# A change to a kernel

A Trainium2 kernel in Tile. Each change is traced through the code before it is run; then its result is given, and at the end why.

## The inputs

From the reference program:

~~~python
D_MODEL = 1024
BATCH = 1
SEQ = 512
DEPTH = 2
S5_WIDTH = D_MODEL // 2
S5_GROUP = 16
S5_GROUPS = S5_WIDTH // S5_GROUP
S5_STATE = 64
DT_MIN = 1e-3
DT_MAX = 1e-1
SB_WIDTH = D_MODEL - S5_WIDTH
SB_HEAD_DIM = 64
SB_HEADS = SB_WIDTH // SB_HEAD_DIM
SB_BLOCK = 128
EVEN_IN = S5_WIDTH + 3 * SB_WIDTH
CONV_WIDTH = D_MODEL
CONV_SIZE = 31
FFN_HIDDEN = 4 * D_MODEL
N_EVEN = (DEPTH + 1) // 2
N_ODD = DEPTH // 2
DEEPNORM_ALPHA = (2 * DEPTH) ** 0.25
DEEPNORM_BETA = (8 * DEPTH) ** -0.25
LN_EPS = 1e-5
kernel_name = "s5_stickbreak_conformer_deepnorm_hybrid"
~~~

The reference program's inputs, by name, type and shape:

~~~text
x: float32 [1, 512, 1024]
ln1_g: float32 [2, 1024]
ln1_b: float32 [2, 1024]
ln2_g: float32 [2, 1024]
ln2_b: float32 [2, 1024]
ffn_w1: float32 [2, 1024, 4096]
ffn_b1: float32 [2, 4096]
ffn_w2: float32 [2, 4096, 1024]
ffn_b2: float32 [2, 1024]
mix_w_in: float32 [1, 1024, 2048]
mix_b_in: float32 [1, 2048]
s5_lambda_re: float32 [1, 32, 64]
s5_lambda_im: float32 [1, 32, 64]
s5_log_dt: float32 [1, 32]
s5_b_re: float32 [1, 32, 64, 16]
s5_b_im: float32 [1, 32, 64, 16]
s5_c_re: float32 [1, 32, 16, 64]
s5_c_im: float32 [1, 32, 16, 64]
s5_d: float32 [1, 512]
s5_w_glu: float32 [1, 512, 1024]
s5_b_glu: float32 [1, 1024]
mix_w_out: float32 [1, 1024, 1024]
mix_b_out: float32 [1, 1024]
conv_w_pw1: float32 [1, 1024, 2048]
conv_b_pw1: float32 [1, 2048]
conv_w_dw: float32 [1, 31, 1024]
conv_b_dw: float32 [1, 1024]
conv_ln_g: float32 [1, 1024]
conv_ln_b: float32 [1, 1024]
conv_w_pw2: float32 [1, 1024, 1024]
conv_b_pw2: float32 [1, 1024]
~~~

## The kernel

This version passes the check below.

~~~python
import math
from contextlib import ExitStack
import concourse.bass as bass
import concourse.tile as tile
from concourse import mybir
from concourse.masks import make_identity
from concourse._compat import with_exitstack
F32 = mybir.dt.float32
F32R = mybir.dt.float32r
I32 = mybir.dt.int32
AF = mybir.ActivationFunctionType
ALU = mybir.AluOpType
PSUM = bass.MemoryType.PSUM
P = 128
T = 512
H = 256
D = 1024
KT = D // P
ALPHA = 4.0 ** 0.25
EPS = 1e-5
MAGIC = 12582912.0
LOG2E = 1.4426950408889634
LN2HI = 0.693359375
LN2LO = -2.12194440e-4
INV2PI = 0.15915494309189535
C1 = 6.28125
C2 = 0.0019350051879882812
C3 = 3.0199159819e-07
TWOPI = 6.2831850
GELU_C = 0.7978845608028654
GELU_A = 0.044715
CONV = 31
PE_TAPS = 8
FFN_BLOCKS = (8, 8, 8, 4, 4)
class Weights:
    def __init__(self, tc, ahead):
        self.tc, self.nc, self.ahead = tc, tc.nc, ahead
        self.slots, self.units, self.raw = [], [], None
        self.done, self.got, self.chunk, self.ready = 0, 0, {}, {}
    def add_slots(self, pool, n):
        self.slots += [(pool, len(self.slots) + i) for i in range(n)]
    def prep_to(self, n):
        with self.tc.high_priority():
            self._prep(n)
    def _prep(self, n):
        nc = self.nc
        while self.done < min(n, len(self.units)):
            key, src, nk, ncol, off, width = self.units[self.done]
            if key not in self.chunk:
                raw = self.raw.tile([P, nk, width], F32, tag="raw", name=f"raw{self.done}", bufs=2)
                nc.sync.dma_start(raw, src)
                self.chunk[key] = raw
            raw = self.chunk[key][:, :, off : off + ncol]
            pool, s = self.slots[self.done % len(self.slots)]
            hi = pool.tile([P, nk, ncol], F32R, tag=f"whi{s}", name=f"whi{self.done}", bufs=1)
            lo = pool.tile([P, nk, ncol], F32R, tag=f"wlo{s}", name=f"wlo{self.done}", bufs=1)
            nc.scalar.copy(hi, raw)
            nc.vector.tensor_sub(lo, raw, hi.bitcast(F32))
            self.ready[self.done] = (hi, lo)
            self.done += 1
    def next(self):
        self.prep_to(self.got + 1 + self.ahead)
        r = self.ready.pop(self.got)
        self.got += 1
        return r
def units_of(name, w, k0, nk, cols, width):
    ncol = 1024 // nk
    out = []
    for c in cols:
        base = c // width * width
        src = w[k0 * P : (k0 + nk) * P, base : base + width].rearrange("(k p) n -> p k n", p=P)
        out.append(((name, k0, base), src, nk, ncol, c - base, width))
    return out
SET = {AF.Sin: "trig_and_small", AF.Exp: "natural_log_exp_and_others", AF.Ln: "natural_log_exp_and_others",
       AF.Tanh: "sigmoid_and_others", AF.Sigmoid: "sigmoid_and_others", AF.Silu: "silu_and_others"}
NOSYNC = mybir.DependencyInfo(mybir.DependencyClass.NoSync, mybir.DependencyReason.DATA)
class Act:
    def __init__(self, tc):
        self.tc, self.nc, self.cur, self.load, self.run = tc, tc.nc, None, None, []
    def __call__(self, out, in_, func, **kw):
        want = SET.get(func)
        if want is None:
            return self.nc.scalar.activation(out, in_, func, **kw)
        if want != self.cur:
            load = self.nc.scalar.preload_act_table_set(want).ins
            for name in self.run:
                self.tc.add_manual_dep(load, name, NOSYNC, reason="table set")
            self.cur, self.load, self.run = want, load, []
        ins = self.nc.scalar.activation(out, in_, func, **kw).ins
        self.tc.add_manual_dep(ins, self.load.name, NOSYNC, reason="table set")
        self.run.append(ins.name)
@with_exitstack
def kernel_body(ctx: ExitStack, tc: tile.TileContext, a: dict, out: bass.AP):
    nc = tc.nc
    act = Act(tc)
    V, S, G, PE = nc.vector, nc.scalar, nc.gpsimd, nc.tensor
    cst = ctx.enter_context(tc.tile_pool(name="cst", bufs=1))
    pgp = ctx.enter_context(tc.tile_pool(name="pgp", bufs=1))
    def const(shape, name, dt=F32):
        return cst.tile(shape, dt, tag=name, name=name)
    def page(name, dt=F32R):
        return pgp.tile([P, T], dt, tag="pg", name=name, bufs=24)
    X = [const([P, T], f"X{j}") for j in range(KT)]
    ident = const([P, P], "ident")
    make_identity(nc, ident)
    cf = const([P, P], "cf")
    ones = const([P, P], "ones", F32R)
    negs = const([P, P], "negs", F32R)
    tri = const([P, P], "tri", F32R)
    V.memset(cf, 1.0 / D)
    V.tensor_copy(ones, cf)
    V.memset(cf, -1.0)
    V.tensor_copy(negs, cf)
    G.affine_select(cf, cf, pattern=[[-1, P]], compare_op=ALU.is_ge, fill=0.0, base=0, channel_multiplier=1)
    V.tensor_copy(tri, cf)
    cb = const([P, 2], "cb")
    V.memset(cb[:, 0:1], EPS)
    V.memset(cb[:, 1:2], math.pi / 2)
    eps_c, hpi_c = cb[:, 0:1], cb[:, 1:2]
    vecs = ["mix_b_in", "s5_b_glu", "mix_b_out", "ln1_g", "ln1_b", "ln2_g", "ln2_b", "ffn_b1", "ffn_b2",
            "conv_b_pw1", "conv_b_dw", "conv_ln_g", "conv_ln_b", "conv_b_pw2"]
    vrow, nrow = {}, 0
    for n in vecs:
        vrow[n] = nrow
        nrow += a[n].shape[0] * a[n].shape[1] // P
    PV = const([P, nrow], "PV")
    bq8 = const([P, 4], "bq8")
    wdw = const([P, KT, CONV], "wdw")
    def pv(n, i):
        return PV[:, vrow[n] + i : vrow[n] + i + 1]
    def split(hi, lo, src, eng=None):
        S.copy(hi, src)
        (eng or V).tensor_sub(lo, src, hi.bitcast(F32))
    def gemm(ps, w, ksl, xs, c0, c1, start=True, stop=True):
        hi, lo = w
        n = len(xs)
        for k in range(n):
            xh, xl = xs[k]
            for i, (u, v) in enumerate(((hi, xh), (hi, xl), (lo, xh))):
                PE.matmul(ps[:, c0:c1], u[:, k, ksl], v[:, c0:c1],
                          start=start and k == 0 and i == 0, stop=stop and k == n - 1 and i == 2)
    wpool = ctx.enter_context(tc.tile_pool(name="mw", bufs=1))
    mix = ExitStack()
    mps = mix.enter_context(tc.tile_pool(name="mps", bufs=2, space=PSUM))
    att = mix.enter_context(tc.tile_pool(name="att", bufs=2))
    s5 = mix.enter_context(tc.tile_pool(name="s5", bufs=1))
    w_in, w_glu, w_out = a["mix_w_in"][0], a["s5_w_glu"][0], a["mix_w_out"][0]
    units = units_of("u", w_in, 0, 8, range(0, 512, 128), 128)
    for p in range(4):
        for s in range(1, 4):
            units += units_of("qkv", w_in, 0, 8, [512 * s + 128 * p], 128)
    for j in range(2):
        units += units_of("glu", w_glu, 0, 4, [256 * j], 256)
        units += units_of("glu", w_glu, 0, 4, [512 + 256 * j], 256)
    units += units_of("mo", w_out, 0, 4, range(0, D, 256), 256)
    def psum(tag, name, bufs):
        return mps.tile([P, T], F32, tag=tag, name=name, bufs=bufs)
    def mm(name):
        return psum("mm", name, 2)
    def zz(name):
        return psum("z", name, 3)
    def s5ps(name):
        return psum("s5", name, 2)
    nat = s5.tile([96, P], F32, tag="nat", name="nat")
    V.memset(nat, 0.0)
    S.dma_start(nat[0:16, :], a["s5_lambda_re"][0].rearrange("(r g) n -> r (g n)", g=2))
    S.dma_start(nat[16:32, :], a["s5_lambda_im"][0].rearrange("(r g) n -> r (g n)", g=2))
    nsm = s5.tile([96, 34], F32, tag="nsm", name="nsm")
    S.dma_start(nsm[32:48, 0:2], a["s5_log_dt"][0].rearrange("(r g) -> r g", g=2))
    S.dma_start(nsm[64:80, 0:32], a["s5_d"][0].rearrange("(r f) -> r f", f=32))
    V.tensor_copy(nat[32:48].rearrange("r (g n) -> r g n", g=2), nsm[32:48, 0:2].unsqueeze(2).broadcast_to([16, 2, 64]))
    V.tensor_copy(nat[64:80].rearrange("r (t f) -> r t f", t=4), nsm[64:80, 0:32].unsqueeze(1).broadcast_to([16, 4, 32]))
    Braw = s5.tile([P, 2, 16, 16], F32, tag="Braw", name="Braw")
    Craw = [s5.tile([P, 4, P], F32, tag="sp", name=f"Craw{i}", bufs=6) for i in range(2)]
    for i, n in enumerate(("re", "im")):
        S.dma_start(Braw[:, i], a[f"s5_b_{n}"][0].rearrange("(r g) n q -> (g n) r q", g=2))
        csrc = a[f"s5_c_{n}"][0].rearrange("(i g) p n -> (g p) i n", i=4)
        for h in range(2):
            S.dma_start(Craw[i][:, :, h * 64 : (h + 1) * 64], csrc)
    xin = []
    with tc.high_priority():
        for j in range(KT):
            xt = att.tile([P, 4, P], F32, tag="spt" if j % 2 else "wt", name=f"xin{j}", bufs=3)
            nc.sync.dma_start(xt, a["x"][0][:, P * j : P * (j + 1)].rearrange("(b p) f -> p b f", p=P))
            xin.append(xt)
    W = Weights(tc, 2)
    W.add_slots(wpool, 3)
    W.raw, W.units = s5, units
    W.prep_to(2)
    rows = s5.tile([P, 2, P], F32, tag="sp", name="rows", bufs=6)
    V.memset(rows, 0.0)
    for n in vecs:
        src = a[n].rearrange("a (r f) -> (a r) f", f=P)
        r0, m = vrow[n], a[n].shape[0] * a[n].shape[1] // P
        done = 0
        while done < m:
            half, at = divmod(r0 + done, P)
            c = min(m - done, P - at)
            S.dma_start(rows[at : at + c, half, :], src[done : done + c])
            done += c
    parp = zz("parp")
    PE.transpose(parp[:, :96], nat, ident[:96, :96])
    par = s5.tile([P, 96], F32, tag="par", name="par")
    V.tensor_copy(par, parp[:, :96])
    xs = []
    for j in range(KT):
        ps = (mm if j % 2 else s5ps)(f"xT{j}")
        for b in range(4):
            PE.transpose(ps[:, b * P : (b + 1) * P], xin[j][:, b, :], ident)
        xh, xl = page(f"x0h{j}"), page(f"x0l{j}")
        split(xh, xl, ps)
        S.mul(X[j], ps, ALPHA)
        xs.append((xh, xl))
    LR, LI, LDT, DD = par[:, 0:16], par[:, 16:32], par[:, 32:48], par[:, 64:80]
    Cd = s5.tile([P, 2, 16, 16], F32, tag="Cd", name="Cd")
    for i in range(2):
        cp = zz(f"cp{i}")
        for b in range(4):
            PE.transpose(cp[:, b * P : (b + 1) * P], Craw[i][:, b, :], ident)
        cv = cp.rearrange("p (r g q) -> p r g q", g=2, q=16)
        for h in range(2):
            hp = slice(h * 64, h * 64 + 64)
            V.tensor_copy(Cd[hp, i], cv[hp, :, h, :])
    cnt = [0]
    def small(w=16, dt=F32):
        cnt[0] += 1
        return s5.tile([P, w], dt, tag=f"sm{cnt[0]}", name=f"sm{cnt[0]}")
    def ts(o, x, s1, s2, op0, op1):
        V.tensor_scalar(o, x, s1, s2, op0=op0, op1=op1)
        return o
    def tt(o, x, y, op):
        V.tensor_tensor(o, x, y, op=op)
        return o
    def stt(o, x, s, y, op0, op1):
        V.scalar_tensor_tensor(o, x, s, y, op0=op0, op1=op1)
        return o
    def exps(x):
        xc = ts(small(), x, -87.0, 88.0, ALU.max, ALU.min)
        k = ts(small(), xc, LOG2E, MAGIC, ALU.mult, ALU.add)
        ts(k, k, MAGIC, None, ALU.subtract, ALU.bypass)
        r = stt(small(), k, -LN2HI, xc, ALU.mult, ALU.add)
        stt(r, k, -LN2LO, r, ALU.mult, ALU.add)
        s = ts(small(), r, 1.0 / math.factorial(8), None, ALU.mult, ALU.bypass)
        for n in range(7, 0, -1):
            stt(s, s, 1.0 / math.factorial(n), r, ALU.add, ALU.mult)
        ki = ts(small(16, I32), k, 127.0, 8388608.0, ALU.add, ALU.mult)
        p2 = ki.bitcast(F32)
        e = stt(small(), s, 1.0, p2, ALU.add, ALU.mult)
        m = tt(small(), s, p2, ALU.mult)
        em1 = stt(small(), p2, -1.0, m, ALU.add, ALU.add)
        return e, em1
    ts(LR, LR, -1e-4, None, ALU.min, ALU.bypass)
    dt, _ = exps(LDT)
    er, em1 = exps(tt(small(), LR, dt, ALU.mult))
    th = tt(small(), LI, dt, ALU.mult)
    kk = ts(small(), th, INV2PI, MAGIC, ALU.mult, ALU.add)
    ts(kk, kk, MAGIC, None, ALU.subtract, ALU.bypass)
    for c in (C1, C2, C3):
        stt(th, kk, -c, th, ALU.mult, ALU.add)
    sn, cs, ab = small(), small(), small()
    act(sn, th, AF.Sin, scale=0.5)
    act(ab, th, AF.Abs)
    act(cs, ab, AF.Sin, bias=hpi_c, scale=-0.5)
    t1 = tt(small(), er, sn, ALU.mult)
    mi = stt(small(), t1, 2.0, cs, ALU.mult, ALU.mult)
    tt(t1, t1, sn, ALU.mult)
    mr = stt(small(), t1, -2.0, em1, ALU.mult, ALU.add)
    d2, t2 = small(), small()
    tt(d2, LR, LR, ALU.mult)
    tt(t2, LI, LI, ALU.mult)
    tt(d2, d2, t2, ALU.add)
    V.reciprocal(d2, d2)
    cr, ci = small(), small()
    tt(cr, mr, LR, ALU.mult)
    tt(t2, mi, LI, ALU.mult)
    tt(cr, cr, t2, ALU.add)
    tt(cr, cr, d2, ALU.mult)
    tt(ci, mi, LR, ALU.mult)
    tt(t2, mr, LI, ALU.mult)
    tt(ci, ci, t2, ALU.subtract)
    tt(ci, ci, d2, ALU.mult)
    PW = s5.tile([P, 2, 5, 16], F32, tag="PW", name="PW")
    V.memset(PW[:, 0, 0, :], 1.0)
    V.memset(PW[:, 1, 0, :], 0.0)
    ts(PW[:, 0, 1, :], mr, 1.0, None, ALU.add, ALU.bypass)
    V.tensor_copy(PW[:, 1, 1, :], mi)
    def cmul(oR, oI, xR, xI, yR, yI, shape):
        m = [s5.tile(shape, F32, tag=f"cm{len(shape)}{i}", name="cm") for i in range(2)]
        tt(m[0], xR, yR, ALU.mult)
        tt(m[1], xI, yI, ALU.mult)
        oR(m[0], m[1])
        tt(m[0], xR, yI, ALU.mult)
        tt(m[1], xI, yR, ALU.mult)
        oI(m[0], m[1])
    def sub_to(o):
        return lambda x, y: tt(o, x, y, ALU.subtract)
    def add_to(o):
        return lambda x, y: tt(o, x, y, ALU.add)
    for k in (2, 3, 4):
        h = 1 if k < 4 else 2
        cmul(sub_to(PW[:, 0, k, :]), add_to(PW[:, 1, k, :]), PW[:, 0, k - h, :], PW[:, 1, k - h, :],
             PW[:, 0, h, :], PW[:, 1, h, :], [P, 16])
    EE = s5.tile([P, 2, 4, 16], F32, tag="EE", name="EE")
    crb, cib = cr.unsqueeze(1).broadcast_to([P, 4, 16]), ci.unsqueeze(1).broadcast_to([P, 4, 16])
    def rev(o, op):
        def f(x, y):
            for k in range(4):
                tt(o[:, 3 - k, :], x[:, k, :], y[:, k, :], op)
        return f
    cmul(rev(EE[:, 0], ALU.subtract), rev(EE[:, 1], ALU.add), PW[:, 0, 0:4, :], PW[:, 1, 0:4, :], crb, cib, [P, 4, 16])
    r4, u4, uh, ul = small(), small(), small(), small()
    tt(r4, er, er, ALU.mult)
    tt(r4, r4, r4, ALU.mult)
    ts(u4, th, 4.0 * INV2PI, None, ALU.mult, ALU.bypass)
    ts(kk, u4, MAGIC, MAGIC, ALU.add, ALU.subtract)
    tt(u4, u4, kk, ALU.subtract)
    ts(uh, u4, 4096.0, MAGIC, ALU.mult, ALU.add)
    ts(uh, uh, MAGIC, 1.0 / 4096.0, ALU.subtract, ALU.mult)
    tt(ul, u4, uh, ALU.subtract)
    cii = s5.tile([P, P], I32, tag="cii", name="cii")
    G.iota(cii, pattern=[[1, P]], base=0, channel_multiplier=0)
    cix = s5.tile([P, P], F32, tag="cix", name="cix")
    V.tensor_copy(cix, cii)
    def q4(x, q):
        return x[:, 4 * q : 4 * q + 4]
    def spage(name, tag="sp", bufs=6):
        return s5.tile([P, 4, P], F32, tag=tag, name=name, bufs=bufs)
    tabs = []
    for q in range(4):
        fa, fb, fr = spage(f"fa{q}"), spage(f"fb{q}"), spage(f"fr{q}")
        cb4 = cix.unsqueeze(1).broadcast_to([P, 4, P])
        V.tensor_tensor(fa, cb4, q4(uh, q).unsqueeze(2).broadcast_to([P, 4, P]), op=ALU.mult)
        V.tensor_tensor(fb, cb4, q4(ul, q).unsqueeze(2).broadcast_to([P, 4, P]), op=ALU.mult)
        ts(fr, fa, MAGIC, MAGIC, ALU.add, ALU.subtract)
        V.tensor_tensor(fa, fa, fr, op=ALU.subtract)
        V.tensor_tensor(fa, fa, fb, op=ALU.add)
        ts(fr, fa, MAGIC, MAGIC, ALU.add, ALU.subtract)
        V.tensor_tensor(fa, fa, fr, op=ALU.subtract)
        tc_, ts_ = spage(f"tc{q}", "tabc", 4), spage(f"ts{q}", "tabs", 4)
        act(ts_, fa, AF.Sin, scale=TWOPI)
        act(fb, fa, AF.Abs)
        act(tc_, fb, AF.Sin, bias=hpi_c, scale=-TWOPI)
        tabs.append((tc_, ts_))
    Gx = s5.tile([P, 2, 4, 4, 2, 16], F32, tag="Gx", name="Gx")
    Cx = s5.tile([P, 2, 4, 5, 2, 16], F32, tag="Cx", name="Cx")
    Tx = s5.tile([P, 4, P], F32, tag="Tx", name="Tx")
    Sx = s5.tile([P, 2, 4, P], F32, tag="Sx", name="Sx")
    for t_ in (Gx, Cx, Tx, Sx):
        V.memset(t_, 0.0)
    U = s5.tile([P, 16, P], F32, tag="U", name="U")
    vv = []
    def halves(o, op, neg=False):
        def f(x, y):
            for h in range(2):
                hp = slice(h * 64, h * 64 + 64)
                dst = o[hp, :, :, h, :]
                if neg:
                    stt(dst, x[hp], -1.0, y[hp], ALU.mult, op)
                else:
                    tt(dst, x[hp], y[hp], op)
        return f
    def s5_quarter(q):
        bR, bI = (q4(Braw[:, i], q).unsqueeze(2).broadcast_to([P, 4, 4, 16]) for i in range(2))
        eR, eI = (EE[:, i, :, 4 * q : 4 * q + 4].rearrange("p t r -> p r t").unsqueeze(3).broadcast_to([P, 4, 4, 16])
                  for i in range(2))
        cmul(halves(Gx[:, 0], ALU.subtract), halves(Gx[:, 1], ALU.add), eR, eI, bR, bI, [P, 4, 4, 16])
        cR, cI = (q4(Cd[:, i], q).unsqueeze(2).broadcast_to([P, 4, 5, 16]) for i in range(2))
        pR, pI = (PW[:, i, :, 4 * q : 4 * q + 4].rearrange("p t r -> p r t").unsqueeze(3).broadcast_to([P, 4, 5, 16])
                  for i in range(2))
        cmul(halves(Cx[:, 0], ALU.subtract), halves(Cx[:, 1], ALU.subtract, True), pR, pI, cR, cI, [P, 4, 5, 16])
        gt = []
        for i in range(2):
            gp = s5ps(f"gp{q}{i}")
            for r in range(4):
                PE.transpose(gp[:, r * P : (r + 1) * P], Gx[:, i, r].rearrange("p t g q -> p (t g q)"), ident)
            g_ = spage(f"gt{q}{i}", f"gt{i}", 1)
            S.copy(g_, gp.rearrange("p (r c) -> p r c", r=4))
            gt.append(g_)
        tp = s5ps(f"tp{q}")
        for r in range(4):
            for t in range(4):
                for i in range(2):
                    PE.matmul(tp[32 * t : 32 * t + 32, r * P + 32 * t : (r + 1) * P],
                              Gx[:, i, r, 3].rearrange("p g q -> p (g q)"),
                              Cx[:, i, r, 0 : 4 - t].rearrange("p t g q -> p (t g q)"),
                              start=i == 0, stop=i == 1, tile_position=(0, 32 * t))
        tpv = tp.rearrange("p (r c) -> p r c", r=4)
        for t in range(4):
            pp = slice(32 * t, 32 * t + 32)
            V.tensor_copy(Tx[pp, :, 32 * t :], tpv[pp, :, 32 * t :])
        co, si = tabs[q]
        vR, vI = s5ps(f"vR{q}"), s5ps(f"vI{q}")
        for r in range(4):
            PE.matmul(vR[:, r * P : (r + 1) * P], gt[0][:, r], U[:, 4 * q + r], start=True, stop=True)
        for r in range(4):
            PE.matmul(vI[:, r * P : (r + 1) * P], gt[1][:, r], U[:, 4 * q + r], start=True, stop=True)
        vRv, vIv = (x.rearrange("p (r c) -> p r c", r=4) for x in (vR, vI))
        m1, m2, m3, m4 = (spage(f"m{k}{q}") for k in range(4))
        tt(m1, vRv, co, ALU.mult)
        tt(m4, vRv, si, ALU.mult)
        tt(m2, vIv, si, ALU.mult)
        tt(m3, vIv, co, ALU.mult)
        G.tensor_tensor(m1, m1, m2, op=ALU.add)
        G.tensor_tensor(m3, m3, m4, op=ALU.subtract)
        for r in range(4):
            rb = r4[:, 4 * q + r : 4 * q + r + 1].broadcast_to([P, P])
            V.tensor_tensor_scan(m2[:, r], rb, m1[:, r], 0.0, op0=ALU.mult, op1=ALU.add)
            V.tensor_tensor_scan(m4[:, r], rb, m3[:, r], 0.0, op0=ALU.mult, op1=ALU.add)
        n1, n2 = spage(f"n1{q}"), spage(f"n2{q}")
        tt(m1, m2, co, ALU.mult)
        G.tensor_tensor(n1, m4, si, op=ALU.mult)
        tt(m3, m4, co, ALU.mult)
        G.tensor_tensor(n2, m2, si, op=ALU.mult)
        tt(Sx[:, 0, :, 1:], m1[:, :, : P - 1], n1[:, :, : P - 1], ALU.subtract)
        tt(Sx[:, 1, :, 1:], m3[:, :, : P - 1], n2[:, :, : P - 1], ALU.add)
        yp = s5ps(f"yp{q}")
        for r in range(4):
            o = yp[:, r * P : (r + 1) * P]
            PE.matmul(o, Tx[:, r], U[:, 4 * q + r], start=True, stop=False)
            for i in range(2):
                PE.matmul(o, Cx[:, i, r, 1:5].rearrange("p t g q -> p (t g q)"), Sx[:, i, r], start=False, stop=i == 1)
        for r in range(4):
            stt(U[:, 4 * q + r], U[:, 4 * q + r], DD[:, 4 * q + r : 4 * q + r + 1], yp[:, r * P : (r + 1) * P], ALU.mult, ALU.add)
        vv.append(U[:, 4 * q : 4 * q + 4])
    def in_proj(tile_i, name):
        w = W.next()
        ps = mm(name)
        gemm(ps, w, slice(0, P), xs, 0, T)
        return ps, pv("mix_b_in", tile_i)
    u0 = mm("u0")
    gemm(u0, W.next(), slice(0, P), xs, 0, T)
    pvp = zz("pvp")
    for i in range(2):
        PE.transpose(pvp[:, i * P : (i + 1) * P], rows[:, i, :], ident)
    V.tensor_copy(PV, pvp[:, :nrow])
    V.tensor_scalar(bq8, PV[:, vrow["mix_b_in"] + 4 : vrow["mix_b_in"] + 8], 0.125, None, op0=ALU.mult)
    Ud = [tc.dram_tile([P, T], F32, name=f"Ud{j}") for j in range(4)]
    for j in range(4):
        ps, b = in_proj(j, f"u{j}") if j else (u0, pv("mix_b_in", 0))
        up = att.tile([P, T], F32, tag="wt", name=f"ue{j}", bufs=3)
        act(up.rearrange("p (t c) -> p c t", t=4), ps.rearrange("p (c t) -> p c t", t=4), AF.Identity, bias=b)
        nc.sync.dma_start(Ud[j], up)
        for t in range(4):
            nc.sync.dma_start(U[32 * t : 32 * t + 32, 4 * j : 4 * j + 4, :],
                              Ud[j].rearrange("(r f) (t c) -> t f r c", r=4, t=4)[t])
    def qkv(p):
        r = []
        for s, n in enumerate("qkv"):
            ps, b = in_proj(4 + 4 * s + p, f"{n}{p}")
            t_ = att.tile([P, T], F32, tag=n, name=f"{n}{p}")
            if s == 0:
                act(t_, ps, AF.Identity, bias=bq8[:, p : p + 1], scale=0.125)
            else:
                act(t_, ps, AF.Identity, bias=b)
            r.append(t_)
        return r
    cat = [None] * KT
    def attention(p, q_, k_, v_):
        vps = zz(f"vt{p}")
        for b in range(4):
            PE.transpose(vps[:, b * P : (b + 1) * P], v_[:, b * P : (b + 1) * P], ident)
        vt = att.tile([P, 4, P], F32, tag="vt", name=f"vt{p}")
        V.tensor_copy(vt, vps.rearrange("p (b c) -> p b c", b=4))
        av = psum("av", f"av{p}", 1)
        for h in range(2):
            R = slice(64 * h, 64 * h + 64)
            sps = {}
            for kb in range(3, -1, -1):
                N, c0, nm = T - P * kb, P * kb, f"{p}{h}{kb}"
                z = zz(f"z{nm}")
                PE.matmul(z[:, :N], k_[R, c0 : c0 + P], q_[R, c0:], start=True, stop=True)
                sp = att.tile([P, T], F32, tag="spt", name=f"sp{nm}", bufs=3)[:, :N]
                act(sp, z[:, :N], AF.Abs)
                act(sp, sp, AF.Exp, scale=-1.0)
                act(sp, sp, AF.Ln, bias=1.0)
                stt(sp, z[:, :N], 0.0, sp, ALU.max, ALU.add)
                G.affine_select(sp[:, :P], sp[:, :P], pattern=[[1, P]], compare_op=ALU.is_gt, fill=0.0,
                                base=0, channel_multiplier=-1)
                hi = att.tile([P, N], F32R, tag=f"sh{kb}", name=f"sh{nm}", bufs=1)
                lo = att.tile([P, N], F32R, tag=f"sl{kb}", name=f"sl{nm}", bufs=1)
                V.tensor_copy(hi, sp)
                V.tensor_sub(lo, sp, hi.bitcast(F32))
                sps[kb] = (hi, lo)
                for k2 in range(3, kb - 1, -1):
                    for i in range(2):
                        PE.matmul(z[:, P * (k2 - kb) : N], tri if k2 == kb else negs, sps[k2][i],
                                  start=False, stop=k2 == kb and i == 1, skip_group_check=True)
                w_ = att.tile([P, T], F32, tag="wt", name=f"w{nm}", bufs=3)[:, :N]
                act(w_, z[:, :N], AF.Exp)
                G.affine_select(w_[:, :P], w_[:, :P], pattern=[[1, P]], compare_op=ALU.is_gt, fill=0.0,
                                base=0, channel_multiplier=-1)
                PE.matmul(av[R, c0:], vt[:, kb, R], w_, start=kb == 3, stop=kb == 0, skip_group_check=True)
        ch, cl = page(f"ch{p}"), page(f"cl{p}")
        split(ch, cl, av)
        cat[4 + p] = (ch, cl)
    ys = []
    def gelu():
        Yd = [tc.dram_tile([P, T], F32, name=f"Yd{j}") for j in range(4)]
        for q in range(4):
            g1 = spage(f"g1{q}")
            act(g1, vv[q], AF.Square)
            ts(g1, g1, GELU_A, 1.0, ALU.mult, ALU.add)
            tt(g1, g1, vv[q], ALU.mult)
            act(g1, g1, AF.Tanh, scale=GELU_C)
            stt(g1, g1, 1.0, vv[q], ALU.add, ALU.mult)
            for t in range(4):
                nc.sync.dma_start(Yd[q].rearrange("(r f) (t c) -> t f r c", r=4, t=4)[t], g1[32 * t : 32 * t + 32])
            yf = att.tile([P, T], F32, tag="wt", name=f"yf{q}", bufs=3)
            nc.sync.dma_start(yf, Yd[q])
            yh, yl = page(f"yh{q}"), page(f"yl{q}")
            act(yh, yf, AF.Copy, scale=0.5)
            stt(yl, yf, 0.5, yh.bitcast(F32), ALU.mult, ALU.subtract)
            ys.append((yh, yl))
    def glu():
        for j in range(2):
            wv, wg = W.next(), W.next()
            for i in range(2):
                m, sl = 2 * j + i, slice(i * P, (i + 1) * P)
                pg_, pv_ = mm(f"gg{m}"), mm(f"gv{m}")
                gemm(pg_, wg, sl, ys, 0, T)
                gemm(pv_, wv, sl, ys, 0, T)
                sg = spage(f"sg{m}").rearrange("p r c -> p (r c)")
                act(sg, pg_, AF.Sigmoid, bias=pv("s5_b_glu", 4 + m))
                o = spage(f"go{m}").rearrange("p r c -> p (r c)")
                stt(sg, pv_, pv("s5_b_glu", m), sg, ALU.add, ALU.mult)
                V.tensor_copy(o.rearrange("p (c t) -> p t c", t=4), sg.rearrange("p (t c) -> p t c", t=4))
                ch, cl = page(f"gh{m}"), page(f"gl{m}")
                split(ch, cl, o)
                cat[m] = (ch, cl)
    h0 = qkv(0)
    s5_quarter(0)
    s5_quarter(1)
    h1 = qkv(1)
    attention(0, *h0)
    s5_quarter(2)
    s5_quarter(3)
    h2 = qkv(2)
    gelu()
    attention(1, *h1)
    h3 = qkv(3)
    attention(2, *h2)
    glu()
    attention(3, *h3)
    def accum(W, nps, xk, name, ncol):
        for j in range(KT):
            if j % (ncol // P) == 0:
                w = W.next()
            ps = nps(f"ac{name}{j}")
            gemm(ps, w, slice((j % (ncol // P)) * P, (j % (ncol // P) + 1) * P), xk, 0, T)
            tt(X[j], X[j], ps, ALU.add)
    accum(W, mm, cat[0:4], "mo", 256)
    mix.close()
    wp2 = ctx.enter_context(tc.tile_pool(name="w2", bufs=1))
    hid = ctx.enter_context(tc.tile_pool(name="hid", bufs=1))
    nps_ = ctx.enter_context(tc.tile_pool(name="nps", bufs=6, space=PSUM))
    sps_ = ctx.enter_context(tc.tile_pool(name="stp", bufs=2, space=PSUM))
    def nps(name):
        return nps_.tile([P, T], F32, tag="n", name=name)
    def stp(name):
        return sps_.tile([P, T], F32, tag="st", name=name)
    PADW = 544
    def hpage(name, dt=F32R, w=T):
        return hid.tile([P, PADW], dt, tag="hid", name=name, bufs=24)[:, :w]
    def tmp2(name, dt=F32):
        return hid.tile([P, T], dt, tag="tmp", name=name, bufs=8)
    units = units_of("mo", w_out, 4, 4, range(0, D, 256), 512)
    for layer in range(2):
        if layer:
            for j in range(0, 1024, 256):
                for i in range(2):
                    units += units_of("pw1", a["conv_w_pw1"][0], 0, 8, [j + 128 * i], 256)
                    units += units_of("pw1", a["conv_w_pw1"][0], 0, 8, [1024 + j + 128 * i], 256)
            units += units_of("pw2", a["conv_w_pw2"][0], 0, 4, range(0, D, 256), 512)
            units += units_of("pw2", a["conv_w_pw2"][0], 4, 4, range(0, D, 256), 512)
        k0 = 0
        for nb in FFN_BLOCKS:
            units += units_of(f"f1{layer}", a["ffn_w1"][layer], 0, 8, range(k0 * P, (k0 + nb) * P, 128), 256)
            units += units_of(f"f2{layer}", a["ffn_w2"][layer], k0, nb, range(0, D, 1024 // nb), 256 if nb == 8 else 512)
            k0 += nb
    W.add_slots(wp2, 3)
    W.raw = wp2
    W.units += units
    def ffn(layer, xs, last):
        k0 = 0
        res = None
        for bi, nb in enumerate(FFN_BLOCKS):
            hs = []
            lead = 4 if bi == 0 else 0
            held = []
            for i in range(lead):
                held.append((W.next(), nps(f"f{layer}{k0 + i}")))
            for c0, c1 in HALVES:
                for w, ps in held:
                    gemm(ps, w, slice(0, P), xs, c0, c1)
            for i in range(nb):
                m = k0 + i
                if i < lead:
                    ps = held[i][1]
                else:
                    w, ps = W.next(), nps(f"f{layer}{m}")
                    gemm(ps, w, slice(0, P), xs, 0, T)
                r = tmp2(f"fr{layer}{m}")
                act(r, ps, AF.Relu, bias=pv("ffn_b1", 32 * layer + m))
                tt(r, r, r, ALU.mult)
                hh, hl = hpage(f"hh{layer}{m}"), hpage(f"hl{layer}{m}")
                split(hh, hl, r)
                hs.append((hh, hl))
            if bi < len(FFN_BLOCKS) - 1:
                accum(W, nps, hs, f"f{layer}{bi}", 1024 // nb)
            else:
                ln = LN(f"f{layer}", tmp2, stp)
                for c0, c1 in tail(W, nps, hs, ln, lambda j: ("ffn_b2", 8 * layer + j)):
                    if res is None and not last:
                        res = new_x(f"xf{layer}")
                    ln_to_x(ln, c0, c1, lambda j: ("ln2_g", 8 * layer + j), lambda j: ("ln2_b", 8 * layer + j), res,
                            keep=not last)
                    if last:
                        write_out(c0, c1)
            k0 += nb
        return res
    def write_out(c0, c1):
        for b in range(c0 // P, c1 // P):
            for f in range(2):
                ps = nps(f"o{b}{f}")
                for i in range(4):
                    PE.transpose(ps[:, i * P : (i + 1) * P], X[4 * f + i][:, b * P : (b + 1) * P], ident)
                o = tmp2(f"ot{b}{f}")
                S.copy(o, ps)
                nc.sync.dma_start(out[0][b * P : (b + 1) * P, 512 * f : 512 * (f + 1)], o)
    class LN:
        def __init__(self, name, tmp, st):
            self.n, self.tmp, self.st, self.s, self.prev = name, tmp, st, {}, {}
        def add(self, j, y, c0, c1):
            if j == 0:
                self.prev[c0] = y
                return
            if j == 1:
                self.s[c0] = self.tmp(f"s{self.n}{c0}")
                G.tensor_tensor(self.s[c0][:, c0:c1], self.prev[c0][:, c0:c1], y[:, c0:c1], op=ALU.add)
            else:
                G.tensor_tensor(self.s[c0][:, c0:c1], self.s[c0][:, c0:c1], y[:, c0:c1], op=ALU.add)
        def colmean(self, src, c0, c1, nm):
            hi, lo = self.tmp(f"{nm}h{self.n}{c0}", F32R), self.tmp(f"{nm}l{self.n}{c0}", F32R)
            split(hi[:, c0:c1], lo[:, c0:c1], src[:, c0:c1])
            ps = self.st(f"{nm}p{self.n}{c0}")
            PE.matmul(ps[:, c0:c1], ones, hi[:, c0:c1], start=True, stop=False)
            PE.matmul(ps[:, c0:c1], ones, lo[:, c0:c1], start=False, stop=True)
            return ps[:, c0:c1]
        def norm(self, ys, c0, c1):
            mu = self.colmean(self.s[c0], c0, c1, "m")
            q = None
            for j, y in enumerate(ys):
                y = y[:, c0:c1]
                tt(y, y, mu, ALU.subtract)
                sq = self.tmp(f"sq{self.n}{c0}{j}")
                act(sq[:, c0:c1], y, AF.Square)
                if q is None:
                    q = sq
                else:
                    G.tensor_tensor(q[:, c0:c1], q[:, c0:c1], sq[:, c0:c1], op=ALU.add)
            var = self.colmean(q, c0, c1, "v")
            r, t_ = self.tmp(f"r{self.n}{c0}")[:, c0:c1], self.tmp(f"t{self.n}{c0}")[:, c0:c1]
            act(r, var, AF.Ln, bias=eps_c)
            act(r, r, AF.Exp, scale=-0.5)
            stt(t_, var, EPS, r, ALU.add, ALU.mult)
            tt(t_, t_, r, ALU.mult)
            ts(t_, t_, -0.5, 1.5, ALU.mult, ALU.add)
            tt(r, r, t_, ALU.mult)
            return r
    def ln_to_x(ln, c0, c1, g, b, xs, keep=True):
        r = ln.norm(X, c0, c1)
        for j in range(KT):
            y = X[j][:, c0:c1]
            tt(y, y, r, ALU.mult)
            ts(y, y, pv(*g(j)), pv(*b(j)), ALU.mult, ALU.add)
            if keep:
                split(xs[j][0][:, c0:c1], xs[j][1][:, c0:c1], y)
                S.mul(y, y, ALPHA)
    HALVES = ((0, H), (H, T))
    def tail(W, nps, xk, ln, bias):
        ws = [W.next() for _ in range(4)]
        for c0, c1 in HALVES:
            for j in range(KT):
                ps = nps(f"tl{ln.n}{c0}{j}")
                gemm(ps, ws[j // 2], slice((j % 2) * P, (j % 2 + 1) * P), xk, c0, c1)
                stt(X[j][:, c0:c1], ps[:, c0:c1], pv(*bias(j)), X[j][:, c0:c1], ALU.add, ALU.add)
                ln.add(j, X[j], c0, c1)
            yield c0, c1
    def new_x(name):
        return [(page(f"{name}h{j}"), page(f"{name}l{j}")) for j in range(KT)]
    ln = LN("a", tmp2, stp)
    xs = None
    gen = tail(W, nps, cat[4:8], ln, lambda j: ("mix_b_out", j))
    for c0, c1 in gen:
        if xs is None:
            xs = new_x("x1")
        ln_to_x(ln, c0, c1, lambda j: ("ln1_g", j), lambda j: ("ln1_b", j), xs)
    xs = ffn(0, xs, False)
    wn = hid.tile([CONV, D], F32, tag="wn", name="wn")
    nc.sync.dma_start(wn, a["conv_w_dw"][0])
    for f in range(2):
        ps = stp(f"wd{f}")
        for i in range(4):
            PE.transpose(ps[:, i * 32 : i * 32 + CONV], wn[:, (4 * f + i) * P : (4 * f + i + 1) * P], ident[:CONV, :CONV])
        V.tensor_copy(wdw[:, 4 * f : 4 * f + 4, :], ps[:, :P].rearrange("p (i t) -> p i t", t=32)[:, :, :CONV])
    wdh = const([P, KT, PE_TAPS], "wdh", F32R)
    wdl = const([P, KT, PE_TAPS], "wdl")
    V.tensor_copy(wdh, wdw[:, :, :PE_TAPS])
    V.tensor_sub(wdl, wdw[:, :, :PE_TAPS], wdh.bitcast(F32))
    lnc = LN("c", tmp2, stp)
    acc = []
    held = []
    for i in range(4):
        held.append((W.next(), nps(f"pw{i}")))
    for c0, c1 in HALVES:
        for w, ps in held:
            gemm(ps, w, slice(0, P), xs, c0, c1)
    PAD = CONV - 1
    for j in range(KT):
        if j < 2:
            vps, gps = held[2 * j][1], held[2 * j + 1][1]
        else:
            vps, gps = nps(f"pv{j}"), nps(f"pg{j}")
            gemm(vps, W.next(), slice(0, P), xs, 0, T)
            gemm(gps, W.next(), slice(0, P), xs, 0, T)
        sg = tmp2(f"csg{j}")
        act(sg, gps, AF.Sigmoid, bias=pv("conv_b_pw1", 8 + j))
        hp = hpage(f"hp{j}", F32, PAD + T)
        V.memset(hp[:, :PAD], 0.0)
        stt(hp[:, PAD:], vps, pv("conv_b_pw1", j), sg, ALU.add, ALU.mult)
        hh, hl = hpage(f"hph{j}", F32R, PAD + T), hpage(f"hpl{j}", F32R, PAD + T)
        split(hh, hl, hp)
        cps = nps(f"cv{j}")
        for t in range(PE_TAPS):
            dh = hid.tile([P, P], F32R, tag="dh", name=f"dh{j}{t}", bufs=3)
            dl = hid.tile([P, P], F32R, tag="dl", name=f"dl{j}{t}", bufs=3)
            G.tensor_tensor(dh, ident, wdh.bitcast(F32)[:, j, t : t + 1].broadcast_to([P, P]), op=ALU.mult)
            G.tensor_tensor(dl, ident, wdl[:, j, t : t + 1].broadcast_to([P, P]), op=ALU.mult)
            for i, (u, v) in enumerate(((dh, hh), (dh, hl), (dl, hh))):
                PE.matmul(cps, u, v[:, t : t + T], start=t == 0 and i == 0, stop=t == PE_TAPS - 1 and i == 2)
        y = hpage(f"cy{j}", F32)
        ts(y, hp[:, PE_TAPS : PE_TAPS + T], wdw[:, j, PE_TAPS : PE_TAPS + 1], pv("conv_b_dw", j), ALU.mult, ALU.add)
        for t in range(PE_TAPS + 1, CONV):
            stt(y, hp[:, t : t + T], wdw[:, j, t : t + 1], y, ALU.mult, ALU.add)
        tt(y, y, cps, ALU.add)
        acc.append(y)
        for c0, c1 in HALVES:
            lnc.add(j, y, c0, c1)
    cs_ = new_x("cs")
    for c0, c1 in HALVES:
        r = lnc.norm(acc, c0, c1)
        for j in range(KT):
            y = acc[j][:, c0:c1]
            tt(y, y, r, ALU.mult)
            act(y, y, AF.Silu, bias=pv("conv_ln_b", j), scale=pv("conv_ln_g", j))
            split(cs_[j][0][:, c0:c1], cs_[j][1][:, c0:c1], y)
    accum(W, nps, cs_[0:4], "pw2", 256)
    ln = LN("p", tmp2, stp)
    xs = None
    for c0, c1 in tail(W, nps, cs_[4:8], ln, lambda j: ("conv_b_pw2", j)):
        if xs is None:
            xs = new_x("x3")
        ln_to_x(ln, c0, c1, lambda j: ("ln1_g", 8 + j), lambda j: ("ln1_b", 8 + j), xs)
    ffn(1, xs, True)
_INS = ["x", "ln1_g", "ln1_b", "ln2_g", "ln2_b", "ffn_w1", "ffn_b1", "ffn_w2", "ffn_b2", "mix_w_in", "mix_b_in",
        "s5_lambda_re", "s5_lambda_im", "s5_log_dt", "s5_b_re", "s5_b_im", "s5_c_re", "s5_c_im", "s5_d", "s5_w_glu",
        "s5_b_glu", "mix_w_out", "mix_b_out", "conv_w_pw1", "conv_b_pw1", "conv_w_dw", "conv_b_dw", "conv_ln_g",
        "conv_ln_b", "conv_w_pw2", "conv_b_pw2"]
def kernel(**inputs):
    import numpy as _np
    import concourse.bacc as _bacc
    import concourse.tile as _tile
    from concourse import mybir as _mybir
    from concourse.bass_utils import run_bass_kernel_spmd as _run
    nc = _bacc.Bacc("TRN2", target_bir_lowering=False, num_devices=1)
    arrays, args = {}, {}
    for name in _INS:
        v = _np.ascontiguousarray(inputs[name])
        arrays[f"in_{name}_dram"] = v
        args[name] = nc.dram_tensor(f"in_{name}_dram", v.shape, _mybir.dt.from_np(v.dtype), kind="ExternalInput").ap()
    o = nc.dram_tensor("out_0_dram", (1, 512, 1024), _mybir.dt.float32, kind="ExternalOutput").ap()
    with _tile.TileContext(nc) as tc:
        kernel_body(tc, args, o)
    r = _run(nc, [arrays], core_ids=[0])
    return r.results[0]["out_0_dram"]
~~~

## The check

Each version is built for the chip and then run in the instruction-level simulator with its race detector on. The run must end, and the outputs must be finite and agree with the reference within bounds. A version can fail by a data race, a semaphore race, a deadlock, NaN or inf, wrong values, a read of memory that it has not written, or a refusal by the build. The simulator fills memory that was never written with NaN and refuses most reads of bytes that still belong to an earlier tile. Tile gives a tile its slot at its first write; tiles of one tag take their slots in the order in which the code first writes them, while other ready work may be reordered; a deadlock over slots is found when the kernel is built.

## Change 1, to the kernel above

~~~diff
--- before.py
+++ after.py
@@ -170,13 +170,6 @@
     S.dma_start(nsm[64:80, 0:32], a["s5_d"][0].rearrange("(r f) -> r f", f=32))
     V.tensor_copy(nat[32:48].rearrange("r (g n) -> r g n", g=2), nsm[32:48, 0:2].unsqueeze(2).broadcast_to([16, 2, 64]))
     V.tensor_copy(nat[64:80].rearrange("r (t f) -> r t f", t=4), nsm[64:80, 0:32].unsqueeze(1).broadcast_to([16, 4, 32]))
-    Braw = s5.tile([P, 2, 16, 16], F32, tag="Braw", name="Braw")
-    Craw = [s5.tile([P, 4, P], F32, tag="sp", name=f"Craw{i}", bufs=6) for i in range(2)]
-    for i, n in enumerate(("re", "im")):
-        S.dma_start(Braw[:, i], a[f"s5_b_{n}"][0].rearrange("(r g) n q -> (g n) r q", g=2))
-        csrc = a[f"s5_c_{n}"][0].rearrange("(i g) p n -> (g p) i n", i=4)
-        for h in range(2):
-            S.dma_start(Craw[i][:, :, h * 64 : (h + 1) * 64], csrc)
     xin = []
     with tc.high_priority():
         for j in range(KT):
@@ -187,6 +180,13 @@
     W.add_slots(wpool, 3)
     W.raw, W.units = s5, units
     W.prep_to(2)
+    Braw = s5.tile([P, 2, 16, 16], F32, tag="Braw", name="Braw")
+    Craw = [s5.tile([P, 4, P], F32, tag="sp", name=f"Craw{i}", bufs=6) for i in range(2)]
+    for i, n in enumerate(("re", "im")):
+        nc.sync.dma_start(Braw[:, i], a[f"s5_b_{n}"][0].rearrange("(r g) n q -> (g n) r q", g=2))
+        csrc = a[f"s5_c_{n}"][0].rearrange("(i g) p n -> (g p) i n", i=4)
+        for h in range(2):
+            nc.sync.dma_start(Craw[i][:, :, h * 64 : (h + 1) * 64], csrc)
     rows = s5.tile([P, 2, P], F32, tag="sp", name="rows", bufs=6)
     V.memset(rows, 0.0)
     for n in vecs:
@@ -196,7 +196,7 @@
         while done < m:
             half, at = divmod(r0 + done, P)
             c = min(m - done, P - at)
-            S.dma_start(rows[at : at + c, half, :], src[done : done + c])
+            nc.sync.dma_start(rows[at : at + c, half, :], src[done : done + c])
             done += c
     parp = zz("parp")
     PE.transpose(parp[:, :96], nat, ident[:96, :96])
@@ -206,7 +206,21 @@
     for j in range(KT):
         ps = (mm if j % 2 else s5ps)(f"xT{j}")
         for b in range(4):
-            PE.transpose(ps[:, b * P : (b + 1) * P], xin[j][:, b, :], ident)
+            last = PE.transpose(ps[:, b * P : (b + 1) * P], xin[j][:, b, :], ident).ins
+        xh, xl = page(f"x0h{j}"), page(f"x0l{j}")
+        split(xh, xl, ps)
+        S.mul(X[j], ps, ALPHA)
+        xs.append((xh, xl))
+    with tc.issue_after(last):
+        pvp = zz("pvp")
+        for i in range(2):
+            PE.transpose(pvp[:, i * P : (i + 1) * P], rows[:, i, :], ident)
+    LR, LI, LDT, DD = par[:, 0:16], par[:, 16:32], par[:, 32:48], par[:, 64:80]
+    xs = []
+    for j in range(KT):
+        ps = (mm if j % 2 else s5ps)(f"xT{j}")
+        for b in range(4):
+            last = PE.transpose(ps[:, b * P : (b + 1) * P], xin[j][:, b, :], ident).ins
         xh, xl = page(f"x0h{j}"), page(f"x0l{j}")
         split(xh, xl, ps)
         S.mul(X[j], ps, ALPHA)
@@ -429,9 +443,6 @@
         return ps, pv("mix_b_in", tile_i)
     u0 = mm("u0")
     gemm(u0, W.next(), slice(0, P), xs, 0, T)
-    pvp = zz("pvp")
-    for i in range(2):
-        PE.transpose(pvp[:, i * P : (i + 1) * P], rows[:, i, :], ident)
     V.tensor_copy(PV, pvp[:, :nrow])
     V.tensor_scalar(bq8, PV[:, vrow["mix_b_in"] + 4 : vrow["mix_b_in"] + 8], 0.125, None, op0=ALU.mult)
     Ud = [tc.dram_tile([P, T], F32, name=f"Ud{j}") for j in range(4)]
~~~

### Trace

1. The diff, hunk by hunk.
- Hunk 1 removes the loads of `Braw` (own tag) and `Craw0/1` (tag "sp", bufs=6) from the Scalar queue.
- Hunk 2 puts them after `W.prep_to(2)` on `nc.sync`, with the same shapes.
- Hunk 3 moves the `rows` loads (tag "sp") from `S` to `nc.sync`.
- Hunk 4 records `last`, moves `pvp = zz("pvp")` (PSUM tag "z", bufs=3) and its two transposes up under `tc.issue_after(last)`, and adds a second copy of the x-transpose loop. It touches tags "mm", "s5", "pg" (bufs=24), `X[j]` and `xin` ("spt", "wt").
- Hunk 5 removes the `pvp` transposes after `u0`. `V.tensor_copy(PV, pvp[:, :nrow])` stays there.

2. Hunks 1 to 3, legality and coverage. Are the loads legal on Sync? They are plain fp32 to fp32 copies with no cast or accumulate. The Trainium skill, "DMA: Bandwidth & Descriptors", puts SP and ACT in the same HWDGE class. `Craw[i]` is fully written by h=0,1 (columns 0:64, 64:128). `rows` is zeroed by `V.memset(rows, 0.0)` before its loads. The "sp" first-write order is Craw0, Craw1, rows: three of six slots. No DMA here needs a slot held by something queued behind it, so these hunks close.

3. Hunk 4, what the code now is. The trailing context of the old loop (`xh, xl = page(...)`, `split`, `S.mul`, `xs.append`) follows the second `for b in range(4)`. The x loop therefore runs twice. The first pass fills `xs`, then `xs = []` drops that list, and the second pass refills it. `X[j]` gets `S.mul(X[j], ps, ALPHA)` twice from the same transposed data, an overwrite and not an accumulation. Values would be unchanged if both passes complete.

4. The "pg" tag. Does the second set of 16 pages exhaust 24 slots? First-pass pages are x0h0..x0l7, 16 tiles. Their only accessors are `S.copy(hi, src)` and `tensor_sub(lo, src, hi.bitcast(F32))`, and nothing reads them later. Second pass j=0..3 takes slots 17 to 24. At j=4 it needs a slot of first-pass x0h0, which is free once that split ends. At j=7 it takes first-pass j=3's slots. This tag alone does not block, and afterwards 16 pages are live, as in the passing code.

5. The `xin` tiles. The lines are
`xt = att.tile([P, 4, P], F32, tag="spt" if j % 2 else "wt", name=f"xin{j}", bufs=3)`
`nc.sync.dma_start(xt, ...)`.
With KT=8, tag "wt" holds xin0, xin2, xin4, xin6 and tag "spt" holds xin1, xin3, xin5, xin7. Each has four tiles on three slots. By hand for "wt": xin0 takes slot 0, xin2 slot 1, xin4 slot 2. The DMA into xin6 must wait until one of these three is released. For "spt", xin7 waits on xin1, xin3 or xin5. A tile is released only after all its accessors finish. In the passing code xin0 has four readers, the transposes at j=0, so xin6 loads after them. Now xin0, xin2 and xin4 are each also read by the second pass, `PE.transpose(ps[:, b * P : (b + 1) * P], xin[j][:, b, :], ident)`. So xin6 cannot load until second-pass j=0, 2 or 4 has run its transposes.

6. Can second-pass j=0 run before first-pass j=6? Its destination is `ps = (mm if j % 2 else s5ps)(f"xT{j}")`, for even j the tag "s5" with bufs=2. The "s5" tiles in code order are first-pass xT0, xT2, xT4, xT6, then second-pass xT0, xT2, xT4, xT6. Tiles of one tag are first written in the order the code writes them. The first write of second-pass xT0 is its b=0 transpose, which reads xin0. It comes after the first write of first-pass xT6, the b=0 transpose that reads `xin[6][:, 0, :]`. That read needs the DMA into xin6. The chain is:
- DMA xin6 needs a "wt" slot.
- A "wt" slot needs second-pass j=0, 2 or 4 transposes done.
- Those need the first write of first-pass xT6.
- That needs DMA xin6.

Reordering of other ready work cannot break it, since every link is a data dependency, a release or the tag's write order. The cycle is closed.

7. Does anything else free a "wt" slot? The later "wt" tiles (`ue{j}`, `w{nm}`, `yf{q}`) come after xin6 in write order and only add demand. The pool `att` has bufs=2, but the call passes `bufs=3`, so three is the count, and xin0, xin2, xin4 hold all three. The odd side has the same cycle. xin7 needs a "spt" slot, held by xin1, xin3 and xin5 until second-pass j=1, 3 or 5. Those write "mm" tiles after first-pass xT7, which reads xin7. The "pg" order agrees: second-pass x0h0 is written after first-pass x0h7.

8. The `issue_after` edge. At that point `last` is the b=3 transpose of first-pass j=7. The `pvp` transposes get a NoSync edge on the same engine and read `rows`. They sit behind a transpose that needs xin7, so they are stuck as a consequence of step 7. The edge itself adds no cycle, because nothing before `last` needs `pvp`.

9. The "z" tag with the moved `pvp`. The order is now parp, pvp, cp0, cp1 on three slots. `parp` is released after `V.tensor_copy(par, parp[:, :96])`, so cp1 takes that slot. `pvp` is held until `V.tensor_copy(PV, pvp[:, :nrow])`, which needs only the two transposes. nrow is 16+8+8+16·4+64+16+16+8+8+8+8 = 224, inside the 256 columns written. The first `pv(...)` read follows that copy in code. Each "z" tile has its own bank. No separate fault arises here.

10. Hunk 5. The removed transposes carried only their dependence on `rows` and `ident`, which moves with them. The name `pvp` is defined earlier, so the read is valid. Space is unchanged, with no new tags and PSUM still 2+3+2+1 = 8 banks.

11. Weighing. The DMA moves and the early `pvp` close cleanly. The duplicated x loop extends the lives of xin0/2/4 and xin1/3/5 past the point where xin6 and xin7 need their slots, while the write order of "s5" and "mm" forbids the second pass from going first. This holds on every schedule and involves slots, so it should be found when the kernel is built, before any simulation. A builder that rotates or drops the dead first pass is not shown in the printed lines, and that pass also writes `X[j]`. The forecast is a deadlock.

Verdict before the run: it deadlocks (chance of passing: 4 in 100).

### Result

The version deadlocked.

~~~text
DeadlockException: Deadlock detected!
Tile xin6_123 (needed by I-124, InstDMACopy from kernel.py::177) is waiting for a slot of tag 'wt' of pool 'att' (bufs=3); all of that tag's slots are held by xin0_111, xin2_115, xin4_119.
Tile xin7_125 (needed by I-126, InstDMACopy from kernel.py::177) is waiting for a slot of tag 'spt' of pool 'att' (bufs=3); all of that tag's slots are held by xin1_113, xin3_117, xin5_121.
Tile whi3_615 (needed by I-617, InstTensorCopy from kernel.py::57) is waiting for a slot of tag 'whi0' of pool 'mw' (bufs=1); all of that tag's slots are held by whi0_129.
Tile raw5_689 (needed by I-690, InstDMACopy from kernel.py::51) is waiting for a slot of tag 'raw' of pool 's5' (bufs=2); all of that tag's slots are held by raw3_613, raw4_651.
Tile whi4_653 (needed by I-655, InstTensorCopy from kernel.py::57) is waiting for a slot of tag 'whi1' of pool 'mw' (bufs=1); all of that tag's slots are held by whi1_135.
If the tiles on a line above must be live at the same time, raise bufs= for their tag or give some of them another tag.
  line 793, in kernel: with _tile.TileContext(nc) as tc:
~~~

## Trying a fix

Steps 3 and 5 to 7 found this fault. The message's `xin6_123` waits on `xin0_111`, `xin2_115`, `xin4_119`; `xin7_125` on `xin1_113`, `xin3_117`, `xin5_121`. The `whi` and `raw` lines are likely consequences. The repair must delete the duplicate loop, keeping `pvp` early.

~~~diff
--- before.py
+++ after.py
@@ -216,14 +216,4 @@
         for i in range(2):
             PE.transpose(pvp[:, i * P : (i + 1) * P], rows[:, i, :], ident)
-    LR, LI, LDT, DD = par[:, 0:16], par[:, 16:32], par[:, 32:48], par[:, 64:80]
-    xs = []
-    for j in range(KT):
-        ps = (mm if j % 2 else s5ps)(f"xT{j}")
-        for b in range(4):
-            last = PE.transpose(ps[:, b * P : (b + 1) * P], xin[j][:, b, :], ident).ins
-        xh, xl = page(f"x0h{j}"), page(f"x0l{j}")
-        split(xh, xl, ps)
-        S.mul(X[j], ps, ALPHA)
-        xs.append((xh, xl))
     LR, LI, LDT, DD = par[:, 0:16], par[:, 16:32], par[:, 32:48], par[:, 64:80]
     Cd = s5.tile([P, 2, 16, 16], F32, tag="Cd", name="Cd")
~~~

With one pass, xin0 is released after its four transposes, so xin6 loads, and xin1 likewise frees a slot for xin7. The first loop still fills `xs` and `X[j]`. The remaining risk is the early `pvp`: it holds one of three "z" slots until the `PV` copy, but that copy needs only its two transposes, and cp1 can take the slot of `parp`. No tag or space total grows, so a pass is expected. Chance of passing: 93 in 100.

The patched version passed the check.

The run confirms that one transpose pass ends the deadlock and that the early `pvp` and the Sync loads pass together in the simulator; it was not run on a chip, and no hunk was tested alone. The patch cures the fault for the check and gives up the second x loop. "The repair must delete" says too much: the message offers `bufs=`, which was not run.

## Why change 1 failed

Two rules decide the case. Tiles of one tag are first written in code order, which is stated with the check; a tile keeps its slot until all its accessors are done, which is how Tile releases tiles. Before the change each `xin[j]` was read in one pass, so one of the first three tiles of each tag could be released for the fourth.

On a chip. The build stops while the instructions are being ordered, so no program exists and nothing reaches a chip.

The trace in hindsight. Steps 5, 6 and 7 hold and decided it: four tiles on three slots, closed by the write order of "s5" and, for the odd side, "mm". The message confirms the holders they name, but not the PSUM link, which rests on the printed tags. The result settles step 11's doubt: the first pass was not dropped, and the build stopped. Step 3's unchanged values were not run with both passes. The patched version keeps the Sync loads and the early `pvp`, in line with steps 2, 8, 9 and 10. The trace did not follow the weight-slot stalls.

To carry over. When a change adds a later read of tiles whose tag has more tiles than `bufs`, check that each waiting tile can still get a slot. Follow the new reader's destination tag: if, for every tile that holds one of the slots, that first write must come after a reader of the waiting tile, the build deadlocks.
